# A change to a kernel

A Trainium2 kernel in raw Bass. Each change is traced through the code before it is run; then its result is given, and at the end why.

## The inputs

From the reference program:

~~~python
D_MODEL = 1024
BATCH = 1
SEQ = 256
DEPTH = 1
HEAD_DIM = 64
N_HEADS_MOBA = 8
N_HEADS_RWKV = 8
W_MOBA = N_HEADS_MOBA * HEAD_DIM
W_RWKV = N_HEADS_RWKV * HEAD_DIM
MOBA_BLOCK = 256
MOBA_TOPK = 3
Q_CHUNK = 32
NUM_BUCKETS = 32
MAX_DISTANCE = 1024
D_FF = 2816
DECAY_LORA = 64
AAA_LORA = 64
GATE_LORA = 160
RMS_EPS = 1e-6
GN_EPS = HEAD_DIM * 1e-5
IN_COLS = 3 * W_MOBA + 3 * W_RWKV + 2 * D_MODEL
kernel_name = "hybrid_moba_rwkv7_macaron"
_drawn_inputs = setup_inputs
def setup_inputs(seed: int = 0) -> dict:
    key = jax.random.key(seed)
    ks = iter(jax.random.split(key, 48))
    L, D = DEPTH, D_MODEL
    nrm = lambda shape, s: s * jax.random.normal(next(ks), shape, jnp.float32)
    uni = lambda shape, lo, hi: jax.random.uniform(next(ks), shape, jnp.float32, lo, hi)
    return {
        "x": jax.random.normal(next(ks), (BATCH, SEQ, D), jnp.float32),
        "rel_bias": nrm((NUM_BUCKETS, N_HEADS_MOBA), 0.1),
        "norm_ffn1": 1.0 + nrm((L, D), 0.05),
        "ffn1_gate": _dense(next(ks), (L, D, D_FF), D),
        "ffn1_up": _dense(next(ks), (L, D, D_FF), D),
        "ffn1_down": _dense(next(ks), (L, D_FF, D), D_FF),
        "norm_mix": 1.0 + nrm((L, D), 0.05),
        "w_in": _dense(next(ks), (L, D, IN_COLS), D),
        "mix_rkv": uni((L, 3, W_RWKV), 0.0, 1.0),
        "mix_wag": uni((L, 3, D), 0.0, 1.0),
        "w_lora_a": _dense(next(ks), (L, D, DECAY_LORA), D),
        "w_lora_b": _dense(next(ks), (L, DECAY_LORA, W_RWKV), DECAY_LORA, 0.1),
        "w0": uni((L, W_RWKV), -6.5, -1.5),
        "a_lora_a": _dense(next(ks), (L, D, AAA_LORA), D),
        "a_lora_b": _dense(next(ks), (L, AAA_LORA, W_RWKV), AAA_LORA, 0.1),
        "a0": nrm((L, W_RWKV), 0.1),
        "g_lora_a": _dense(next(ks), (L, D, GATE_LORA), D),
        "g_lora_b": _dense(next(ks), (L, GATE_LORA, W_RWKV), GATE_LORA),
        "k_k": 0.85 + nrm((L, W_RWKV), 0.05),
        "k_a": 1.0 + nrm((L, W_RWKV), 0.05),
        "r_k": nrm((L, N_HEADS_RWKV, HEAD_DIM), 0.1),
        "ln_x_w": 1.0 + nrm((L, W_RWKV), 0.05),
        "ln_x_b": nrm((L, W_RWKV), 0.02),
        "proj_a": _dense(next(ks), (L, W_MOBA, D), W_MOBA),
        "proj_b": _dense(next(ks), (L, W_RWKV, D), W_RWKV),
        "w_out": _dense(next(ks), (L, D, D), D),
        "norm_ffn2": 1.0 + nrm((L, D), 0.05),
        "ffn2_gate": _dense(next(ks), (L, D, D_FF), D),
        "ffn2_up": _dense(next(ks), (L, D, D_FF), D),
        "ffn2_down": _dense(next(ks), (L, D_FF, D), D_FF),
        "norm_final": 1.0 + nrm((D,), 0.05),
    }
def setup_inputs(seed=0):
    import zlib
    import numpy as np
    out = dict(_drawn_inputs(seed))
    spreads = {}
    factors = {'rel_bias': 6.669,
     'w_lora_a': 8.0,
     'w_lora_b': 8.0,
     'a_lora_a': 4.762,
     'a_lora_b': 4.783,
     'a0': 4.563,
     'k_k': 5.559,
     'k_a': 3.994,
     'ln_x_w': 4.118,
     'ln_x_b': 8.0,
     'norm_ffn2': 2.935}
    for name, (base, spread) in spreads.items():
        noise = np.random.default_rng([zlib.crc32(name.encode()), seed]).standard_normal(out[name].shape)
        drawn = base * np.exp(spread * noise) if base else spread * noise
        out[name] = __import__('jax').numpy.asarray(drawn.astype(out[name].dtype))
    for name, factor in factors.items():
        out[name] = (out[name] * factor).astype(out[name].dtype)
    return out
~~~

## The kernel

This version passes the check below. Parts that the changes do not touch are left out, as marked.

~~~python
from contextlib import ExitStack
import concourse.bass as bass
from concourse import mybir
import numpy as np
F32 = mybir.dt.float32
F32R = mybir.dt.float32r
ALU = mybir.AluOpType
ACT = mybir.ActivationFunctionType
P = 128
T = 256
D = 1024
KD = D // P
# ... lines 13 to 28 left out
NDOWN = len(KS) * D // W
# ... lines 30 to 36 left out
N_PROJ = N_GATE + 2 * D // W
N_OUT = N_PROJ + D // W
N_FFN2 = N_OUT + D // W
# ... lines 40 to 42 left out
for _name, _cols in (("norm_ffn1", KD), ("norm_mix", KD), ("norm_ffn2", KD), ("norm_final", KD),
                     ("mix_wag", 3 * KD), ("mix_rkv", 3 * HT), ("w0", HT), ("a0", HT), ("k_k", HT),
                     ("k_a", HT), ("r_k", HT), ("ln_x_w", HT), ("ln_x_b", HT)):
    VECS[_name] = (sum(c for _, c in VECS.values()), _cols)
NVEC = sum(c for _, c in VECS.values())
CONSTS = ("ident", "mean_d", "head_sum", "head_mean")
C_EPS = 2 * P
C_FIRST = C_EPS + 2
CCOL = {name: i * P + (2 if i >= 2 else 0) for i, name in enumerate(CONSTS)}
CHUNK = ("sui", "centre", "low_a", "low_r", "g2", "lev2", "lev4", "lev8", "lev16", "lev32")
KCOL = {name: len(CONSTS) * P + 2 + i * C for i, name in enumerate(CHUNK)}
# ... lines 54 to 57 left out
C_ALL = C_NEG + 384
def shape_constants():
# ... lines 60 to 63 left out
    mats = {
        "ident": eye, "mean_d": np.full((P, P), 1.0 / D),
# ... lines 66 to 87 left out
x_in0 x_in1 w0_mid w0_in w1_in vec_in first_in const_in gain1_in gain1_T gain1_ready vecT x_T x_loaded vec_ready
# ... lines 89 to 106 left out
final_T final_copied final_copied_act out_stored
""".split()
def trunk(nc, A, consts, out):
    bias_dram = nc.dram_tensor("bias_rows", (H, 16, 384), F32, kind="Internal").ap()
    with ExitStack() as ctx:
        def sb(name, shape, dt=F32, scope=ctx):
            return scope.enter_context(nc.sbuf_tensor(name, shape, dt))
        sg = {n: ctx.enter_context(nc.semaphore(n)) for n in SIGNALS}
        w_landed = [ctx.enter_context(nc.semaphore(f"w_landed{i}")) for i in range(2)]
        two = [ctx.enter_context(nc.psum_tensor(f"two{i}", [P, 2, 512], F32)) for i in range(4)]
        bank = [two[i // 2][:, i % 2] for i in range(8)]
# ... lines 118 to 121 left out
        cst = sb("cst", [P, C_ALL])
# ... lines 123 to 128 left out
        def mat(name):
            return cst[:, CCOL[name]:CCOL[name] + P]
        def inner(name):
            return cst[:, KCOL[name]:KCOL[name] + C].unsqueeze(1).to_broadcast([P, 2 * HT, C])
        def inner4(name):
            return cst[:, KCOL[name]:KCOL[name] + C].unsqueeze(1).unsqueeze(1).to_broadcast([P, 2, HT, C])
# ... lines 135 to 140 left out
        ident = mat("ident")
# ... lines 142 to 144 left out
        with ExitStack() as sc:
# ... lines 146 to 153 left out
            out_tok = sb("out_tok", [P, 2, D], scope=sc)
            x_tok = sb("x_tok", [P, 2, D], scope=sc)
            raw3 = h_f
            raw2 = out_tok[:].rearrange("p a d -> p (a d)").rearrange("p (c w) -> p c w", c=KD)
# ... lines 158 to 160 left out
        with ExitStack() as mix:
# ... lines 162 to 195 left out
            with ExitStack() as sc:
# ... lines 197 to 200 left out
                flat = out_tok[:].rearrange("p a d -> p (a d)")
# ... lines 202 to 216 left out
                bias = mb("bias", [P, H, T], scope=sc)
                lg = mb("lg", [P, 2, 3 * P], scope=sc)
                pt = mb("pt", [P, 2, 3 * P], scope=sc)
                stat = mb("stat", [P, H, 8], scope=sc)
                qk = mb("qk", [P, 2 * HT, T], scope=sc)
                va = AXX[:].rearrange("p a J j t -> p a (J j t)")[:, 2:4]
            with ExitStack() as sc:
                NA = mb("NA", [P, 2, 2, HT, C], scope=sc)
                KK = mb("KK", [P, 2, 2, HT, 2 * C], scope=sc)
                G = mb("G", [P, 2, 2, HT, C], scope=sc)
                state = mb("state", [P, 2, HT, C], scope=sc)
                gx = mb("gx", [P, HT, P], scope=sc)
                gs = mb("gs", [P, 2, 2 * H], scope=sc)
                BR = mb("BR", [P, 2, 2, 2, HT, C], scope=sc)
                RR, bct = BR[:, 0], BR[:, 1]
                kct = mb("kct", [P, 2, 2, HT, C], scope=sc)
                TT = vv[:].rearrange("p j t -> p (j t)").rearrange("p (J j s t) -> p s J j t", s=2, J=2, j=HT)
                TTs = vv[:].rearrange("p j t -> p (j t)").rearrange("p (J j a) -> p J j a", J=2, j=HT)
                IU = kkn[:].rearrange("p j t -> p (j t)").rearrange("p (s J j t) -> p s J j t", s=2, J=2, j=HT)
                ASa, ASx, rhf = TT, IU, G
            tokens_scope.close()
            with ExitStack() as sc:
                ybhi = mb("ybhi", [P, HT, T], F32R, scope=sc)
                yblo = mb("yblo", [P, HT, T], F32R, scope=sc)
                pa = mb("pa", [P, 2, 2, T], scope=sc)
                mg = mb("mg", [P, KD, T], scope=sc)
                mhi = mb("mhi", [P, KD, T], F32R, scope=sc)
                mlo = mb("mlo", [P, KD, T], F32R, scope=sc)
        NORM_BANKS = (2, 3)
        Y_BANKS = (0, 4)
# ... lines 247 to 252 stand in the diff
                  A["ffn2_gate"][0].rearrange("(c p) f -> p c f", p=P)]
        up_w = [A["ffn1_up"][0].rearrange("(c p) f -> p c f", p=P),
                A["ffn2_up"][0].rearrange("(c p) f -> p c f", p=P)]
        down_w = [A["ffn1_down"][0].rearrange("(c p) f -> p c f", p=P),
                  A["ffn2_down"][0].rearrange("(c p) f -> p c f", p=P)]
        w_in = A["w_in"][0].rearrange("(c p) f -> p c f", p=P)
        proj_w = [A["proj_a"][0].rearrange("(c p) f -> p c f", p=P),
                  A["proj_b"][0].rearrange("(c p) f -> p c f", p=P)]
# ... lines 261 to 266 stand in the diff
            src = (src if len(src.shape) == 1 else src.rearrange(flat)).rearrange("(c p) -> c p", p=P)
            engine.dma_start(vec_rows[at:at + cols, :], src).then_inc(signal, 16)
        block = ctx.enter_context(nc.Block())
        @block.sync
        def _(sp):
            def load(n, half, slot, src, kts=KD, first=0):
                if not isinstance(n, int) or n >= 2:
# ... lines 274 to 280 stand in the diff
            for f, base, down in FFN:
                if f == 0:
                    sp.dma_start(raw[0][:, 0:2], gate_w[0][:, 0:2, 0:W]).then_inc(w_landed[0], 16)
                    sp.dma_start(raw[0][:, 2:4], gate_w[0][:, 2:4, 0:W]).then_inc(sg["w0_mid"], 16)
                    sp.wait_ge(sg["x_in0"], 16)
                    sp.dma_start(raw[0][:, 4:KD], gate_w[0][:, 4:KD, 0:W]).then_inc(sg["w0_in"], 16)
                    sp.wait_ge(sg["x_in1"], 16)
                    sp.dma_start(raw[1][:, 0:4], up_w[0][:, 0:4, 0:W]).then_inc(sg["w1_in"], 16)
                    sp.wait_ge(w_landed[0], 16)
                    sp.dma_start(raw[1][:, 4:KD], up_w[0][:, 4:KD, 0:W]).then_inc(w_landed[1], 16)
                    sp.dma_start(raw2, gate_w[0][:, :, W:2 * W]).then_inc(w_landed[0], 16)
                    sp.dma_start(cst[:, C_FIRST:C_ALL], consts[:, C_FIRST:C_ALL]).then_inc(sg["const_in"], 16)
                    for name in list(VECS)[1:]:
                        vector_rows(sp, name, sg["vec_in"])
                    sp.dma_start(rel[:], A["rel_bias"]).then_inc(sg["vec_in"], 16)
                    sp.wait_ge(w_landed[1], 16)
                    sp.dma_start(raw3[:], up_w[0][:, :, W:2 * W]).then_inc(w_landed[1], 16)
                    sp.wait_ge(sg["lo_ready"], 1)
                    sp.wait_ge(w_landed[0], 32)
                    sp.dma_start(raw[0][:], gate_w[0][:, :, 2 * W:3 * W]).then_inc(w_landed[0], 16)
                    sp.wait_ge(sg["lo_ready"], 2)
                    sp.wait_ge(w_landed[1], 32)
                    sp.dma_start(raw[1][:], up_w[0][:, :, 2 * W:3 * W]).then_inc(w_landed[1], 16)
                else:
                    load(base, base // 2, 0, gate_w[f][:, :, 0:W])
                    load(base + 1, base // 2, 1, up_w[f][:, :, 0:W])
                with sp.Fori(1 if f else 3, NG) as i:
                    load(2 * i + base, None, 0, gate_w[f][:, :, bass.ts(i, W)])
                    load(2 * i + base + 1, None, 1, up_w[f][:, :, bass.ts(i, W)])
                with sp.Fori(0, D // W // 2) as jp:
                    for t in range(6):
                        k0 = sum(KS[:t % 3])
                        load(6 * jp + (down + t), None, t % 2,
                             down_w[f][:, k0:k0 + KS[t % 3], bass.ds(jp * (2 * W) + (t // 3) * W, W)], KS[t % 3])
                if f == 0:
                    with sp.Fori(0, 3 * WM // W // 2) as i:
                        for s in range(2):
                            load(2 * i + N_RKV + s, None, s,
                                 w_in[:, :, bass.ds(i * (2 * W) + (3 * WM + s * W), W)])
                    with sp.Fori(0, 3 * WM // W // 2) as i:
                        for s in range(2):
                            load(2 * i + N_QK + s, None, s, w_in[:, :, bass.ds(i * (2 * W) + s * W, W)])
                    with sp.Fori(0, 2 * D // W // 2) as i:
                        for s in range(2):
                            load(2 * i + N_GATE + s, None, s,
                                 w_in[:, :, bass.ds(i * (2 * W) + (6 * WM + s * W), W)])
                    for c in range(D // W):
                        s, cols = c % 2, slice(c * W, (c + 1) * W)
                        if c < 2:
                            sp.wait_ge(sg["lo_ready"], N_PROJ + c - 1)
                        else:
                            sp.wait_ge(sg["pa_lo"], c - 1)
                        sp.dma_start(raw[s][:, 0:HT], proj_w[0][:, :, cols]).then_inc(sg[f"pa_in{s}"], 16)
                        if c >= 2:
                            sp.wait_ge(sg["lo_ready"], N_PROJ + c - 1)
                        sp.dma_start(raw[s][:, HT:2 * HT], proj_w[1][:, :, cols]).then_inc(w_landed[s], 16)
                    with sp.Fori(0, D // W // 2) as i:
# ... lines 338 to 349 stand in the diff
        def _(pool):
            lora_a = [A[name][0].rearrange("(c p) n -> p c n", p=P) for name in ("w_lora_a", "a_lora_a", "g_lora_a")]
            pool.wait_ge(sg["first_in"], 16)
            for a in range(0, P, 32):
                for h in range(2):
                    one_hot = ident[a:a + 32, a + 16 * h:a + 16 * h + 1].to_broadcast([32, HD])
                    nc.gpsimd.tensor_copy(pick[a:a + 32, h * HD:(h + 1) * HD], one_hot).then_inc(sg["pick_ready"], 1)
            pool.wait_ge(sg["pick_ready"], 8)
            pool.wait_ge(sg["multiplied"], 1)
            nc.gpsimd.memset(lora_whi[:, :, 4 * P + 64:5 * P].bitcast(F32), 0.0).then_inc(sg["pads_zero"], 1)
            nc.gpsimd.memset(lora_wlo[:, :, 4 * P + 64:5 * P].bitcast(F32), 0.0).then_inc(sg["pads_zero"], 1)
            pool.wait_ge(sg["multiplied"], 3)
            pool.dma_start(s_wa[:, :, 0:DL], lora_a[0]).then_inc(sg["lora_a_in"], 16)
            pool.wait_ge(sg["multiplied"], 4)
            pool.dma_start(s_wa[:, :, DL:P], lora_a[1]).then_inc(sg["lora_a_in"], 16)
            for half in range(2):
                ks_ = slice(4 * half, 4 * half + 4)
                pool.wait_ge(sg["multiplied"], 5 + half)
                pool.dma_start(s_g[:, ks_], lora_a[2][:, ks_]).then_inc(sg["lora_a_in"], 16)
            pool.wait_ge(sg["multiplied"], 7)
            pool.wait_ge(sg["bias_row_sb"], 1)
            pool.dma_start(bias_dram, bias_sb[:].unsqueeze(1).to_broadcast([H, 16, 384])).then_inc(sg["bias_out"], 16)
            pool.wait_ge(sg["vec_ready"], 1)
            pool.wait_ge(sg["lora_a_in"], 64)
            for c in range(KD):
                nc.gpsimd.tensor_scalar(m_wa[:, c, 0:DL], s_wa[:, c, 0:DL], v("mix_wag", c), None,
                                        ALU.mult).then_inc(sg["lora_mix"], 1)
                nc.gpsimd.tensor_scalar(m_wa[:, c, DL:P], s_wa[:, c, DL:P], v("mix_wag", KD + c), None,
                                        ALU.mult).then_inc(sg["lora_mix"], 1)
# ... lines 379 to 421 left out
            for J in range(2):
                pool.wait_ge(sg["kk_raw"], 2 * J + 2)
                both = cst[:, KCOL["low_a"]:KCOL["low_a"] + 2 * C].unsqueeze(1).to_broadcast([P, 2 * HT, 2 * C])
# ... lines 425 to 450 left out
        def _(act):
# ... lines 452 to 471 left out
            def rms_root(q, cols=slice(0, T)):
                act.wait_ge(sg["mean_sq"], q)
                nc.scalar.activation(rstd[:, cols], bank[4][:, cols], ACT.Sqrt,
                                     bias=cst[:, C_EPS:C_EPS + 1]).then_inc(sg["rms_ready"], 1)
            def h_hi(q, j, dst):
# ... lines 477 to 483 left out
                for m in range(2):
                    src = x[:, 2 * j + m] if q else bank[X_BANKS[j]][:, m * T:(m + 1) * T]
                    last = nc.scalar.activation(dst[:, 2 * j + m], src, ACT.Identity, scale=v(GAINS[q], 2 * j + m))
# ... lines 487 to 498 left out
            def ffn(f, base, down):
                g0 = NG * f
                def body(i, nexts):
# ... lines 502 to 515 left out
                    nc.scalar.activation(hid_hi[:, bass.ds(i * 2, 2)], prod[:], ACT.Copy).then_inc(sg["hid_hi"], 1)
# ... lines 517 to 521 left out
                        lora_part_hi("mix", 24, slice(3 * P, 4 * P), m_g[1][:, :, 0:P], slice(4, KD))
                def nexts(i):
                    return [lambda s=s: hi(2 * i + (base + 2 + s), i + (base // 2 + 2), s) for s in range(2)]
                if f == 1:
                    rms_root(2)
                body(0, nexts(0) if f else [lambda: None, fourth_hi])
                if f == 0:
                    act.wait_ge(sg["vecT"], 1)
                    nc.scalar.activation(vec[:, KD:NVEC], bank[5][:, KD:NVEC], ACT.Copy).then_inc(sg["vec_ready"], 1)
                if f == 0:
                    for i in range(1, 8):
                        body(i, nexts(i))
                with act.Fori(1 if f else 8, NG - 1) as i:
                    body(i, nexts(i))
                body(NG - 1, [lambda s=s: hi(down + s, down // 2 + 1, s) for s in range(2)])
                if f == 0:
                    act.wait_ge(sg["vec_ready"], 1)
                for s in range(NDOWN):
                    if s == NDOWN - 1 and f == 0:
                        h_hi(1, 3, hhi_m)
                        square(1, 3)
                    if s + 2 < NDOWN:
                        hi(down + s + 2, (down + s + 2) // 2 + 1, s % 2, KS[(s + 2) % 3])
                    elif f == 0:
                        hi(down + s + 2, (down + s + 2) // 2 + 1, s % 2)
                    if s % 3 == 2 and s < NDOWN - 1 and f == 0:
                        h_hi(1, s // 3, hhi_m)
                        square(1, s // 3)
                    if s % 3 == 2 and s < NDOWN - 1 and f == 1:
# ... lines 551 to 556 stand in the diff
            act.wait_ge(sg["gain1_ready"], 1)
            for j in range(4):
                h_hi(0, j, hhi_f)
                first_hi(0, j)
            for j in range(4):
                act.wait_ge(sg[f"x_in{j // 2}"], 16)
                if j:
                    act.wait_ge(sg["first_norm"], j)
                nc.scalar.activation(prod[:].rearrange("p m t -> p (m t)"),
                                     x_tok[:, j % 2, j // 2 * (D // 2):(j // 2 + 1) * (D // 2)], ACT.Square,
                                     accum_out=tok[:, j:j + 1]).then_inc(sg["first_norm"], 1)
                if j < 3:
                    first_hi(1, j)
            act.wait_ge(sg["first_norm"], 5)
            nc.scalar.activation(tok[:, 6:8], tok[:, 4:6], ACT.Sqrt, bias=cst[:, C_EPS:C_EPS + 1],
                                 scale=1.0 / D).then_inc(sg["rms_ready"], 1)
            first_hi(1, 3)
            act.wait_ge(w_landed[0], 32)
            act.wait_ge(sg["multiplied"], 1)
            nc.scalar.activation(whi[0][:, 0:4], raw2[:, 0:4], ACT.Copy).then_inc(sg["first_hi"], 1)
            nc.scalar.activation(whi[0][:, 4:KD], raw2[:, 4:KD], ACT.Copy).then_inc(sg["hi_ready"], 1)
            act.wait_ge(sg["first_norm"], 8)
            nc.scalar.activation(rstd[:, 0:T], bank[4][:, 0:T], ACT.Copy).then_inc(sg["first_norm"], 1)
            nc.scalar.activation(idle[:, 0:1], idle[:, 0:1], ACT.Silu)
            ffn(0, N_FFN1, N_DOWN1)
            def weights_exp(h):
                act.wait_ge(sg["logits"], 2 * h + 2)
                for q, (lo_, hi_) in enumerate(((0, 2 * P), (2 * P, 3 * P))):
                    nc.scalar.activation(lg[:, h % 2, lo_:hi_], lg[:, h % 2, lo_:hi_], ACT.Exp,
# ... lines 586 to 690 left out
            def norm_root(J):
                act.wait_ge(sg["gvar"], J + 1)
                nc.scalar.activation(gs[:, J, 0:H], bank[NORM_BANKS[J]][:, 0:H], ACT.Sqrt,
                                     bias=cst[:, C_EPS + 1:C_EPS + 2]).then_inc(sg["gstd"], 1)
# ... lines 695 to 735 left out
            nc.scalar.activation(gs[:, 0, 0:2], cst[:, C_EPS:C_EPS + 2], ACT.Sqrt)
# ... lines 737 to 758 left out
            hi_half(2, 0)
            normed_hi(1)
            gate_sigmoid(6)
            gate_sigmoid(7)
            hi_half(3, 0)
            for c in range(4):
                if c < 2:
                    hi_half(c + 2, 1)
                if c >= 2:
                    hi_at(N_PROJ + c + 2)
                act.wait_ge(sg["merged"], c + 1)
                nc.scalar.activation(mhi[:, 2 * c:2 * c + 2], mg[:, 2 * c:2 * c + 2], ACT.Copy).then_inc(sg["m_hi"], 1)
            for c in range(3):
                hi_at(N_OUT + c + 2)
                h_hi(2, c, hhi_f)
                square(2, c)
            act.wait_ge(w_landed[1], 16 * landings(N_FFN2 + 1))
            act.wait_ge(sg["multiplied"], N_FFN2)
            nc.scalar.activation(whi[1][:, 0:4], raw[1][:, 0:4], ACT.Copy).then_inc(sg["first_hi"], 1)
            h_hi(2, 3, hhi_f)
            square(2, 3)
            nc.scalar.activation(whi[1][:, 4:KD], raw[1][:, 4:KD], ACT.Copy).then_inc(sg["hi_ready"], 1)
            ffn(1, N_FFN2, N_DOWN2)
            act.wait_ge(sg["x_ffn_odd"], 1)
            nc.scalar.activation(idle[:, 1:2], idle[:, 1:2], ACT.Sqrt)
            act.wait_ge(sg["x_ffn_even"], 1 + KD)
            nc.scalar.activation(prod[:, 0], x[:, KD - 2], ACT.Square).then_inc(sg["last_sq"], 1)
            act.wait_ge(sg["x_ffn_odd"], 1 + KD)
# ... lines 787 to 797 stand in the diff
            chain = [0]
            def link(ins):
                chain[0] += 1
                ins.then_inc(sg["dve_chain"], 1)
                dve.wait_ge(sg["dve_chain"], chain[0])
            def lo(n, slot, kts=KD):
                dve.wait_ge(sg["hi_ready"], n + 1)
                nc.vector.tensor_tensor(wlo[slot][:, 0:kts], raw[slot][:, 0:kts],
                                        whi[slot][:, 0:kts].bitcast(F32), ALU.subtract).then_inc(sg["lo_ready"], 1)
            def first_lo(n, i):
                if i == 3:
                    dve.wait_ge(sg["hi_ready"], n + 1)
                else:
                    dve.wait_ge(sg["first_hi"], 3 * n + i + 1)
                ks_ = slice(2 * i, 2 * i + 2)
                nc.vector.tensor_tensor(wlo[n][:, ks_], raw[n][:, ks_], whi[n][:, ks_].bitcast(F32), ALU.subtract)\
                    .then_inc(sg["lo_ready"] if i == 3 else sg["first_lo"], 1)
            def gained_lo(q, j):
                dve.wait_ge(sg["hhi_ready"], 4 * q + j + 1)
                hh, hl = (hhi_m, hlo_m) if q == 1 else (hhi_f, hlo_f)
                for m in range(2):
                    src = x[:, 2 * j + m] if q else bank[X_BANKS[j]][:, m * T:(m + 1) * T]
                    last = nc.vector.scalar_tensor_tensor(out=hl[:, 2 * j + m], in0=src, scalar=v(GAINS[q], 2 * j + m),
                                                          in1=hh[:, 2 * j + m].bitcast(F32), op0=ALU.mult,
                                                          op1=ALU.subtract)
                last.then_inc(sg["hlo_ready"], 1)
            def square_sum(q, c):
                dve.wait_ge(sg["sq_one"], 3 * (q - 1) + c)
                dve.wait_ge(sg["sq_sum"], 5 * q - 5 + c)
# ... lines 827 to 844 left out
            def ffn(f, base, down, third_lo=None):
                g0 = NG * f
                def body(i, nexts):
# ... lines 848 to 877 left out
                    nc.vector.tensor_tensor(hid_lo[:, bass.ds(i * 2, 2)], prod[:],
                                            hid_hi[:, bass.ds(i * 2, 2)].bitcast(F32),
# ... lines 880 to 902 left out
                if f == 0:
                    for i in range(1, 9):
                        body(i, nexts(i))
                        if i == 1:
                            dve.wait_ge(sg["bias_row"], 1)
                            nc.vector.tensor_tensor(bias_sb[:], bank[6][0:H, 0:384], cst[0:H, C_NEG:C_NEG + 384],
# ... lines 909 to 914 left out
                for s in range(NDOWN):
# ... lines 916 to 922 left out
                    if s % 3 == 1:
                        for m in range(2):
                            if m == 0:
                                dve.wait_ge(sg["down_first"], j + f * (D // W) + 1)
# ... lines 927 to 931 left out
                            if f == 1:
                                dve.wait_ge((sg["x_ffn_even"], sg["x_ffn_odd"])[m], j + f * (D // W) + 2)
# ... lines 934 to 959 left out
            for j in range(2):
                nc.vector.tensor_scalar(prod[:, 0, j * P:(j + 1) * P], ident, tok[:, 6 + j:7 + j], float(D),
# ... lines 962 to 1015 left out
            def logits(i):
# ... lines 1017 to 1021 left out
                for q, (at, keys) in enumerate(((0, 2 * P), (2 * P, P))):
# ... lines 1023 to 1036 left out
            for c in range(12):
# ... lines 1038 to 1076 left out
                if c == 8:
# ... lines 1078 to 1080 left out
                    for b in range(2):
                        bs = slice(64 * b, 64 * b + 64)
                        eye = cst[bs, C_SUI:C_SUI + C].unsqueeze(1).to_broadcast([64, HT, C])
# ... lines 1084 to 1267 left out
                    lo_half(c + 2, 1)
                if c == 2:
                    lo(N_PROJ + c + 2, c % 2)
                elif c == 3:
                    dve.wait_ge(sg["hi_ready"], N_PROJ + c + 3)
                    nc.vector.tensor_tensor(wlo[1][:, 0:4], raw[1][:, 0:4], whi[1][:, 0:4].bitcast(F32), ALU.subtract)
                dve.wait_ge(sg["m_hi"], c + 1)
                nc.vector.tensor_tensor(mlo[:, 2 * c:2 * c + 2], mg[:, 2 * c:2 * c + 2],
                                        mhi[:, 2 * c:2 * c + 2].bitcast(F32), ALU.subtract).then_inc(sg["m_lo"], 1)
            nc.vector.tensor_tensor(wlo[1][:, 4:KD], raw[1][:, 4:KD], whi[1][:, 4:KD].bitcast(F32), ALU.subtract)\
                .then_inc(sg["lo_ready"], 1)
            for c in range(4):
                dve.wait_ge(sg["multiplied"], N_OUT + c + 1)
                nc.vector.tensor_tensor(x[:, 2 * c:2 * c + 2], x[:, 2 * c:2 * c + 2], bank2(4 + c % 2),
                                        ALU.add).then_inc(sg["x_mix"], 1)
                dve.wait_ge(sg["x_mix"], c + 1)
                if c < 3:
                    lo(N_OUT + c + 2, c % 2)
                    gained_lo(2, c)
                    if c:
                        square_sum(2, c)
            dve.wait_ge(sg["first_hi"], 8)
            nc.vector.tensor_tensor(wlo[1][:, 0:4], raw[1][:, 0:4], whi[1][:, 0:4].bitcast(F32), ALU.subtract)\
                .then_inc(sg["first_lo"], 1)
            gained_lo(2, 3)
            square_sum(2, 3)
            halves_sum(9)
            dve.wait_ge(sg["hi_ready"], N_FFN2 + 2)
            nc.vector.tensor_tensor(wlo[1][:, 4:KD], raw[1][:, 4:KD], whi[1][:, 4:KD].bitcast(F32), ALU.subtract)\
# ... lines 1297 to 1305 stand in the diff
            mm = nc.tensor.matmul
            def part(dst, lhsT, rhs, start=False):
                return mm(dst, lhsT, rhs, start=start, stop=True, skip_group_check=True)
            def three(dst, slot, k_, cols, xh, xl, start, stop):
                mm(dst, whi[slot][:, k_, cols], xl, start=start, stop=False)
                mm(dst, wlo[slot][:, k_, cols], xh, start=False, stop=False)
                return mm(dst, whi[slot][:, k_, cols], xh, start=False, stop=stop)
            def strip(j):
                return slice(32 * j, 32 * j + 32)
            def mean_square(q):
                pe.wait_ge(sg["sq_sum"], 5 * q)
                if q == 1:
                    for j in range(2):
                        part(bank[4][:, T + j:T + j + 1], sqsum[:, 0, j * P:(j + 1) * P], mat("mean_d")[:, 0:1], j == 0)
                for j in range(4):
                    last = part(bank[4][strip(j), 0:T], mat("mean_d")[:, strip(j)], sqsum[:, 0], q != 1)
                last.then_inc(sg["mean_sq"], 1)
            def columns(dst, slot, hh, hl, q=None, ks=range(KD)):
                for m in range(2):
                    if q is not None and m == 1:
                        mean_square(q)
                    for c in ks:
                        if q is not None and m == 0 and c % 2 == 0:
                            pe.wait_ge(sg["hlo_ready"], 4 * q + c // 2 + 1)
                        last = three(dst[:, m * T:(m + 1) * T], slot, c, slice(m * P, (m + 1) * P),
                                     hh[:, c], hl[:, c], c == ks[0], c == ks[-1])
                return last
            def late_pair(dst, slot, hh, hl, signal, first):
# ... lines 1334 to 1341 left out
                            last = part(dst[:, m * T:(m + 1) * T], whi[slot][:, c, cols], hh[:, c])
                return last
            def first_chunk(n):
                s = n % 2
                for pair in range(4):
                    pe.wait_ge(sg["hlo_ready"], pair + 1)
                    if pair == (2 if n == 2 else 3):
                        pe.wait_ge(sg["lo_ready"], n + 1)
                    elif pair < 3:
                        pe.wait_ge(sg["first_lo"], 7 if n == 2 else 3 * n + pair + 1)
                    if n == 2 and pair == 0:
                        pe.wait_ge(sg["gate_taken"], 1)
                    if n == 1 and pair == 3:
                        pe.wait_ge(sg["first_norm"], 7)
                        for j in range(2):
                            last = part(bank[4][:, j * P:(j + 1) * P], mat("mean_d"), prod[:, 0, j * P:(j + 1) * P], j == 0)
                        last.then_inc(sg["first_norm"], 1)
                    for m in range(2):
                        for c in (2 * pair, 2 * pair + 1):
                            dst, cols = bank[s][:, m * T:(m + 1) * T], slice(m * P, (m + 1) * P)
                            part(dst, whi[s][:, c, cols], hlo_f[:, c], m + c == 0)
                            part(dst, wlo[s][:, c, cols], hhi_f[:, c])
                            last = part(dst, whi[s][:, c, cols], hhi_f[:, c])
                last.then_inc(sg["multiplied"], 1)
            def ffn(f, base, down, q):
                g0 = NG * f
                def chunk(i, s, q_=None, led=False):
                    pe.wait_ge(sg["lo_ready"], 2 * i + (base + 1 + s))
                    if not isinstance(i, int) or i + g0 > 0:
# ... lines 1371 to 1377 stand in the diff
                    first_chunk(1)
                    first_chunk(2)
                    pe.wait_ge(sg["vec_in"], 16 * len(VECS))
                    pe.wait_ge(sg["gain1_ready"], 1)
                    nc.tensor.transpose(bank[5][:, 0:NVEC], vec_rows[:], ident[0:NVEC, 0:NVEC]).then_inc(sg["vecT"], 1)
                    pe.wait_ge(sg["const_in"], 16)
                    pe.wait_ge(sg["x_loaded"], 4)
                    mm(bank[6][0:H, 0:384], rel[:], cst[0:NB, C_HOT:C_HOT + 384], start=True, stop=True)\
                        .then_inc(sg["bias_row"], 1)
                    chunk(1, 1, led=True)
                else:
                    pe.wait_ge(sg["lo_ready"], base + 1)
                    pe.wait_ge(sg["gate_taken"], g0)
                    late_pair(bank[0], 0, hhi_f, hlo_f, "hlo_ready", 4 * q + 1).then_inc(sg["multiplied"], 1)
                    pe.wait_ge(sg["first_lo"], 8)
                    pe.wait_ge(sg["up_taken"], g0)
                    mean_square(q)
                    for m in range(2):
                        for c in range(KD):
                            if m == 0 and c == 4:
                                pe.wait_ge(sg["lo_ready"], base + 2)
                            last = three(bank[1][:, m * T:(m + 1) * T], 1, c, slice(m * P, (m + 1) * P),
                                         hhi_f[:, c], hlo_f[:, c], c == 0, c == KD - 1)
                    last.then_inc(sg["multiplied"], 1)
                with pe.Fori(1 if f else 2, NG) as i:
                    chunk(i, 0)
                    chunk(i, 1)
                with pe.Fori(0, D // W // 2) as jp:
                    for t in range(6):
# ... lines 1407 to 1410 left out
                        for m in range(2):
                            if part_ == 0:
                                pe.wait_ge((sg["x_ffn_even"], sg["x_ffn_odd"])[m], 2 * jp + (f * (D // W) + half + 1))
# ... lines 1414 to 1425 left out
            pe.wait_ge(sg["first_in"], 16)
# ... lines 1427 to 1476 left out
            for b in range(2):
                last = part(bank[7][64 * b:64 * b + 64, T:2 * T], cst[0:2 * (GL - P), C_FOLD:C_HOT], sum_e[:, 0:T], True)
# ... lines 1479 to 1485 left out
            def head_sums(dst, src):
                for j in range(HT):
                    last = part(dst[strip(j), 0:T], mat("head_sum")[:, HD - 16:HD + 16], src[:, j], True)
                return last
            def spread(b, src):
                for j in range(HT):
                    last = part(bank[b + j][:], pick[strip(j)], src[strip(j)].rearrange("p s t -> p (s t)"), True)
# ... lines 1493 to 1504 left out
            for j in range(HT):
                last = part(bank[2 + j][:, 0:T], lgB1[strip(j)], tg1[strip(j)])
# ... lines 1507 to 1581 left out
            def gate_part(count):
                for _ in range(count):
                    c, piece = 16 + gate_pieces[0] // 16, gate_pieces[0] % 16
                    gate_pieces[0] += 1
                    m, k_, s = piece // KD, piece % KD, c % 2
                    if piece == 0:
# ... lines 1588 to 1592 left out
                    if piece == 15:
                        last.then_inc(sg["multiplied"], 1)
            def two_blocks(dst, src, J, j, rows):
                at = (J * HT + j) * C
                return nc.tensor.transpose(dst[:, at:at + C], src, cst[rows, C_SUI:C_SUI + C])
            def centred():
                for J, j, par, c, cols in cells():
                    last = part(spot((3, 5)[par], c ^ par, J, j), vv[halves(par), j, cols],
                                cst[halves(par), KCOL["centre"]:KCOL["centre"] + C], J + j == 0)
# ... lines 1602 to 1632 left out
            def norm_var(J):
                pe.wait_ge(sg["sq_even"], J + 1)
                pe.wait_ge(sg["sq_odd"], 2 * J + 2)
                for j in range(HT):
                    last = part(bank[NORM_BANKS[J]][:, 2 * j:2 * j + 2], tmp[:, j, J * P:(J + 1) * P],
                                mat("head_mean")[:, 0:P:HD], j == 0)
# ... lines 1639 to 1777 left out
                    for b in range(2):
                        last = part(y_spot(q % 2 ^ b, b, q // 2, j), start_of(q, b, j), rhf[halves(b), q % 2 ^ b, q // 2, j])
                last.then_inc(sg["y_done"], 1)
            pe.wait_ge(sg["rh_ready"], 4)
            y_inside(0)
            state_product(2)
            y_state(1)
            gate_part(2)
            assert gate_pieces[0] == 64
            pe.wait_ge(sg["rh_ready"], 6)
            y_inside(1)
            y_state(2)
            pe.wait_ge(sg["st_ready"], 4)
            norm_var(0)
            y_state(3)
            def proj_a(c, m):
                if m == 0:
                    pe.wait_ge(sg["pa_lo"], c + 1)
                if m == 0 and c >= 2:
                    pe.wait_ge(sg["pa_taken"], c - 1)
                s = c % 2
                for j in range(HT):
                    last = three(bank[PROJ_BANKS[s][0]][:, m * T:(m + 1) * T], s, j, slice(m * P, (m + 1) * P),
                                 yahi[:, j], yalo[:, j], j == 0, j == HT - 1)
                if m == 1:
                    last.then_inc(sg["proj_a"], 1)
            pe.wait_ge(sg["mix_taken"], 19)
            proj_a(0, 0)
            norm_spread(0)
# ... lines 1807 to 1812 stand in the diff
            pe.wait_ge(sg["mix_taken"], 20)
            for c in range(4):
                s = c % 2
                if c >= 2:
                    proj_a(c, 0)
                    proj_a(c, 1)
                pe.wait_ge(sg["lo_ready"], N_PROJ + c + 1)
                if c >= 2:
                    pe.wait_ge(sg["merged"], c - 1)
                for m in range(2):
                    for j in range(HT):
                        if c + m == 0 and j == 2:
                            pe.wait_ge(sg["yb_lo"], 4)
                        last = three(bank[PROJ_BANKS[s][1]][:, m * T:(m + 1) * T], s, HT + j, slice(m * P, (m + 1) * P),
                                     ybhi[:, j], yblo[:, j], j == 0, j == HT - 1)
                last.then_inc(sg["multiplied"], 1)
            for c in range(4):
                pe.wait_ge(sg["lo_ready"], N_OUT + c + 1)
                if c >= 2:
                    pe.wait_ge(sg["x_mix"], c - 1)
                if c == 0:
                    late_pair(bank[4], 0, mhi, mlo, "m_lo", 1).then_inc(sg["multiplied"], 1)
                    continue
                for m in range(2):
                    for k_ in range(KD):
                        last = three(bank[4 + c % 2][:, m * T:(m + 1) * T], c % 2, k_, slice(m * P, (m + 1) * P),
                                     mhi[:, k_], mlo[:, k_], k_ == 0, k_ == KD - 1)
                last.then_inc(sg["multiplied"], 1)
            ffn(1, N_FFN2, N_DOWN2, 2)
            def final(c):
                pe.wait_ge(sg["gained"], c + 1)
# ... lines 1844 to 1850 stand in the diff
                    last = part(bank[4][:, T + j:T + j + 1], total[:, j * P:(j + 1) * P], mat("mean_d")[:, 0:1],
                                first and j == 0)
                return last
            final(0)
            final(1)
            pe.wait_ge(sg["sq_sum"], 15)
            final_square(sqsum[:, 0], True)
            pe.wait_ge(sg["last_sq"], 2)
            final_square(prod[:, 1]).then_inc(sg["mean_sq"], 1)
            for c in range(2, KD):
                final(c)
_INS = ("x", "rel_bias", "norm_ffn1", "ffn1_gate", "ffn1_up", "ffn1_down", "norm_mix", "w_in", "mix_rkv",
        "mix_wag", "w_lora_a", "w_lora_b", "w0", "a_lora_a", "a_lora_b", "a0", "g_lora_a", "g_lora_b", "k_k",
        "k_a", "r_k", "ln_x_w", "ln_x_b", "proj_a", "proj_b", "w_out", "norm_ffn2", "ffn2_gate", "ffn2_up",
        "ffn2_down", "norm_final")
def kernel(**inputs):
    import concourse.bacc as bacc
    from concourse.bass_utils import run_bass_kernel_spmd
    nc = bacc.Bacc("TRN2", target_bir_lowering=False, num_devices=1)
    arrays, args = {}, {}
    for name in _INS:
        a = np.ascontiguousarray(inputs[name])
        arrays[f"in_{name}"] = a
        args[name] = nc.dram_tensor(f"in_{name}", a.shape, mybir.dt.from_np(a.dtype), kind="ExternalInput").ap()
    arrays["in_consts"] = shape_constants()
    consts = nc.dram_tensor("in_consts", (P, C_ALL), F32, kind="ExternalInput").ap()
    out = nc.dram_tensor("out_x", (1, T, D), F32, kind="ExternalOutput").ap()
    trunk(nc, args, consts, out)
    r = run_bass_kernel_spmd(nc, [arrays], core_ids=[0])
    return r.results[0]["out_x"]
~~~

## The check

Each version is built for the chip and then run in the instruction-level simulator with its race detector on. The run must end, and the outputs must be finite and agree with the reference within bounds. A version can fail by a data race, a semaphore race, a deadlock, NaN or inf, wrong values, a read of memory that it has not written, or a refusal by the build. The simulator fills memory that was never written with NaN and refuses most reads of bytes that still belong to an earlier tile.

## Change 1, to the kernel above

~~~diff
--- before.py
+++ after.py
@@ -247,6 +247,7 @@
         PROJ_BANKS = ((6, 7), (0, 1))
         FINAL = ((0, 1), (5, 6))
         X_BANKS = (2, 3, 6, 7)
+        PIECES = ((0, 2), (2, 4), (4, KD))
         yy = r
         GAINS = ("norm_ffn1", "norm_mix", "norm_ffn2", "norm_final")
         gate_w = [A["ffn1_gate"][0].rearrange("(c p) f -> p c f", p=P),
@@ -261,6 +262,8 @@
         w_out = A["w_out"][0].rearrange("(c p) f -> p c f", p=P)
         FFN = ((0, N_FFN1, N_DOWN1), (1, N_FFN2, N_DOWN2))
         NG = FF // W
+        def piece(j, c0, c1):
+            return bank[FINAL[c0 // 4][j]][:, c0 % 4 * P:(c0 % 4 + c1 - c0) * P]
         def vector_rows(engine, name, signal):
             (at, cols), src = VECS[name], A[name]
             flat = {1: "d -> d", 2: "l d -> (l d)", 3: "l a d -> (l a d)"}[len(src.shape)]
@@ -274,7 +277,6 @@
                     sp.wait_ge(sg["lo_ready"], n - 1)
                 sp.dma_start(raw[slot][:, first:first + kts], src).then_inc(w_landed[slot], 16)
             xs = A["x"][0].rearrange("(j p) d -> p j d", p=P)
-            sp.dma_start(cst[:, 0:C_FIRST], consts[:, 0:C_FIRST]).then_inc(sg["first_in"], 16)
             for half in range(2):
                 ds = slice(half * D // 2, (half + 1) * D // 2)
                 sp.dma_start(x_tok[:, :, ds], xs[:, :, ds]).then_inc(sg[f"x_in{half}"], 16)
@@ -338,12 +340,12 @@
                         for s in range(2):
                             load(2 * i + N_OUT + s, None, s, w_out[:, :, bass.ds(i * (2 * W) + s * W, W)])
             os = out[0].rearrange("(j p) d -> p j d", p=P)
-            for g in range(2):
-                for j in range(2 - g):
+            for g, (c0, c1) in enumerate(PIECES):
+                for j in range(1 if c1 == KD else 2):
                     sp.wait_ge((sg["final_copied"], sg["final_copied_act"])[j], g + 1)
-                    ds = slice(g * D // 2, (g + 1) * D // 2)
+                    ds = slice(c0 * P, c1 * P)
                     sp.dma_start(os[:, j, ds], out_tok[:, j, ds]).then_inc(sg["out_stored"], 16)
-            sp.wait_ge(sg["out_stored"], 4 * 16)
+            sp.wait_ge(sg["out_stored"], 2 * len(PIECES) * 16)
         def landings(n):
             return n // 2 + 1
         @block.gpsimd
@@ -551,6 +553,7 @@
                         act.wait_ge(sg["x_ffn_even"], 2 + D // W + s // 3)
                         act.wait_ge(sg["x_ffn_odd"], 2 + D // W + s // 3)
                         square(3, s // 3)
+            act.dma_start(cst[:, 0:C_FIRST], consts[:, 0:C_FIRST]).then_inc(sg["first_in"], 16)
             vector_rows(act, "norm_ffn1", sg["gain1_in"])
             act.wait_ge(sg["x_ffn_odd"], 1)
             nc.scalar.activation(idle[:, 0:1], idle[:, 0:1], ACT.Sqrt)
@@ -787,11 +790,11 @@
             nc.scalar.activation(prod[:, 1], x[:, KD - 1], ACT.Square).then_inc(sg["last_sq"], 1)
             rms_root(3, slice(T, T + 2))
             act.wait_ge(sg["rstd_ready"], 4)
-            for g in range(2):
+            for g, (c0, c1) in enumerate(PIECES):
                 act.wait_ge(sg["final_T"], g + 1)
-                nc.scalar.activation(out_tok[:, 1, g * 512:(g + 1) * 512], bank[FINAL[g][1]][:], ACT.Identity,
+                nc.scalar.activation(out_tok[:, 1, c0 * P:c1 * P], piece(1, c0, c1), ACT.Identity,
                                      scale=rstd[:, T + 1:T + 2]).then_inc(sg["final_copied_act"], 1)
-            act.wait_ge(sg["final_copied_act"], 2)
+            act.wait_ge(sg["final_copied_act"], len(PIECES))
             act.dma_start(out[0].rearrange("(j p) d -> p j d", p=P)[:, 1, D // 2:], out_tok[:, 1, D // 2:]).then_inc(sg["out_stored"], 16)
         @block.vector
         def _(dve):
@@ -1297,9 +1300,9 @@
                 .then_inc(sg["lo_ready"], 1)
             ffn(1, N_FFN2, N_DOWN2)
             inverse_rms(3, slice(T, T + 2))
-            for g in range(2):
+            for g, (c0, c1) in enumerate(PIECES):
                 dve.wait_ge(sg["final_T"], g + 1)
-                nc.vector.tensor_scalar(out_tok[:, 0, g * 512:(g + 1) * 512], bank[FINAL[g][0]][:],
+                nc.vector.tensor_scalar(out_tok[:, 0, c0 * P:c1 * P], piece(0, c0, c1),
                                         rstd[:, T:T + 1], None, ALU.mult).then_inc(sg["final_copied"], 1)
         @block.tensor
         def _(pe):
@@ -1371,7 +1374,7 @@
                         pe.wait_ge((sg["gate_taken"], sg["up_taken"])[s], i + g0)
                     if led:
                         for j in range(4):
-                            part(bank[7][strip(j), 0:T], mat("mean_d")[:, strip(j)], x[:, 0], True)
+                            part(bank[7][strip(j), 0:P], mat("mean_d")[:, strip(j)], x[:, 0, 0:P], True)
                     columns(bank[s], s, hhi_f, hlo_f, q_).then_inc(sg["multiplied"], 1)
                 if f == 0:
                     first_chunk(0)
@@ -1807,6 +1810,8 @@
             norm_var(1)
             proj_a(0, 1)
             norm_spread(1)
+            for j in range(4):
+                part(bank[1][strip(j), 0:T], mat("mean_d")[:, strip(j)], x[:, 0], True)
             proj_a(1, 0)
             proj_a(1, 1)
             pe.wait_ge(sg["yb_lo"], 3)
@@ -1844,7 +1849,7 @@
                 for j in range(2):
                     last = nc.tensor.transpose(bank[FINAL[c // 4][j]][:, c % 4 * P:(c % 4 + 1) * P],
                                                h_f[:, c, j * P:(j + 1) * P], ident)
-                if c % 4 == 3:
+                if c + 1 in [c1 for _, c1 in PIECES]:
                     last.then_inc(sg["final_T"], 1)
             def final_square(total, first=False):
                 for j in range(2):
~~~

### Trace

1. Hunks in order.
- `PIECES = ((0, 2), (2, 4), (4, KD))`: new constant.
- `piece(j, c0, c1)`: slice of `bank[FINAL[c0 // 4][j]]`.
- SP: the `cst[:, 0:C_FIRST]` load is removed.
- SP tail: three store groups, `out_stored` target `2 * len(PIECES) * 16`.
- ACT: the same `cst` load is issued there, on `first_in`.
- ACT tail: three copies into `out_tok[:, 1]`, then a wait for `final_copied_act` 3.
- DVE tail: three copies into `out_tok[:, 0]`.
- PE `led` dummy matmuls: 128 columns of bank 7 instead of 256.
- PE: four new dummy matmuls into `bank[1]` after `norm_spread(1)`.
- PE `final`: `final_T` is raised after c = 1, 3, 7.

2. Slices. `piece(j,0,2)` is `bank[FINAL[0][j]][:, 0:256]`, `piece(j,2,4)` is columns 256:512 of that same bank, and `piece(j,4,8)` is columns 0:512 of `bank[FINAL[1][j]]`. With `FINAL = ((0, 1), (5, 6))`, DVE reads banks 0, 0, 5 and ACT reads banks 1, 1, 6. The destinations are 0:256, 256:512 and 512:1024, equal in shape to the sources. Column placement agrees with `c % 4 * P` in `final`. Closed.

3. Counts. `c + 1 in [2, 4, 8]` raises `final_T` three times, and both readers wait for 1, 2, 3. SP stores for g = 0 two rows, g = 1 two rows, g = 2 one row (`1 if c1 == KD else 2`): five stores. ACT stores row 1 of `D // 2:`, the sixth. 6 * 16 = 96 = `2 * 3 * 16`. SP waits `final_copied` 1, 2, 3 and `final_copied_act` 1, 2. The ACT store waits for 3, so its 512:1024 range is written. No store is missing or doubled. Closed.

4. Moved load. Does any reader lose its order? PE and Pool still wait `first_in` 16, and exactly one DMA raises it. ACT itself uses `cst[:, C_EPS:C_EPS + 1]` as a bias after `gain1_ready` and `first_norm` 5; those depend on PE work that begins behind `pe.wait_ge(sg["first_in"], 16)`. The range 0:258 is disjoint from SP's `C_FIRST:C_ALL`. The ACT queue may issue a plain HWDGE load, as the Trainium skill states for SP and ACT. ACT waits on nothing printed between the block's definitions and this DMA. No cycle is seen.

5. `led` dummy. It writes bank 7, columns 0:128 per strip, reading `x[:, 0, 0:P]`, behind the existing `x_loaded` 4 wait. This is a subset of the earlier footprint with matching shape (32 by 128). Closed.

6. New dummy in `bank[1]`. Operands: `mean_d` and `x[:, 0]`, both SBUF F32, output four strips of 32 partitions by 256. Does it overwrite live data? `PROJ_BANKS = ((6, 7), (0, 1))`, so bank 1 is next written by the second projection of c = 1, with `j == 0` as start, so later sums begin afresh. The prior tenant is another matter: the second projection runs after `yb_lo` waits, while the dummy comes before them. `Y_BANKS = (0, 4)` and `NORM_BANKS = (2, 3)` do not name bank 1, but the body of `norm_spread` is left out, so its destination cannot be settled. This stays an open, unproven risk.

7. The final transposes again, now for ordering against the readers. PE order is `final(0)`, `final(1)`, the `sq_sum` 15 wait, `final_square`, the `last_sq` 2 wait, `final_square(prod[:, 1])` with `mean_sq`, then `for c in range(2, KD): final(c)`. With c = 1, `final_T` becomes 1 before `mean_sq`. After `mean_sq`, PE's only printed wait per c is `pe.wait_ge(sg["gained"], c + 1)`.

8. Reader side. `rms_root(3, ...)` on ACT waits `mean_sq`, takes a square root and raises `rms_ready`; DVE's `inverse_rms(3, ...)` produces `rstd`; ACT then waits `rstd_ready` 4. At that moment `final_T` has long been 1, so DVE starts `tensor_scalar` from bank 0 columns 0:256 and ACT starts its `activation` from bank 1 columns 0:256.

9. Question: can PE be writing banks 0 and 1 then? `final(2)` writes `bank[0][:, 256:384]` and `bank[1][:, 256:384]`; `final(3)` writes 384:512 of both. All are on 128 partitions, so every quadrant is shared with the readers. No wait on PE covers `final_copied` or `final_copied_act`; no reader wait covers c = 2 or 3 before piece 0. Could `gained` order them? `final` needs `gained` so that `h_f[:, c]` exists; its producer lines are left out. If the gains run before the root, PE runs beside the root and the copies. If they ran after the first copy they could close it, but the old sequence required `final_T` 1 after c = 3 before the first copy, so all of `gained` 1 to 4 was necessarily reached without any final copy done. Those producers are not altered, so `gained` cannot wait for the copy. The accesses are unordered.

10. Timing. Four transposes follow `mean_sq` at once, while the readers wait for an ACT square root, the DVE inverse and two semaphore hops. Overlap is plausible, not certain, in time; as an ordering question nothing separates them. Bytes are disjoint (0:256 against 256:512), so values would be right. The Trainium skill's PSUM page says, however, that engines must be kept apart by bank and quadrant, that a PE write with a VectorE or ScalarE read in one bank and quadrant raises `PSUM_COLLISION` even for disjoint columns, and that reads then return wrong data.

11. Contrast with the previous grouping: the copies of c = 0..3 waited until both banks were full, and PE went on in banks 5 and 6. The third piece keeps that property, because `final_T` 3 follows c = 7. The second piece does as well: `final_T` 2 follows c = 3 and later writes go to banks 5 and 6. Only piece 0 is exposed, on both banks.

12. Weighing. Counts, slices, the moved load and the stores close. The bank 1 dummy is unproven because of left-out lines. The strongest finding is step 9: reads of piece 0 in banks 0 and 1 beside `final(2)` and `final(3)` writing the same banks, with no semaphore between. Whether the detector reports disjoint columns of a bank leaves some doubt. The forecast is a data race in the form of a PSUM bank conflict.

Verdict before the run: it fails with a data race (chance of passing: 33 in 100).

### Result

The version failed with a data race.

~~~text
PsumBankConflict: PSUM bank conflict (core 0): Activation READ(two0) and the earlier PE WRITE(two0) both use PSUM bank 1, partitions 0-31, and nothing orders them: the earlier instruction is PE instruction #5646 and engine Activation is only synchronized with PE instructions through #5642.
Prior Instruction I-5838 :  PE Matmult out=[dt.float32@two0_set+896:[[1024, 128], [1, 128]]] in=[dt.float32@cst_set:[[1986, 128], [1, 128]], dt.float32@h_f_set+896:[[2048, 128], [1, 128]]] start_tensor_calc=True stop_tensor_calc=True is_transpose=True tile_size=(128, 128) tile_position=(0, 0)  update:S[final_T]++1
Current Instruction I-1161 : ACT Activation wait:S[final_T]>=1 out=[dt.float32@out_tok_set+1024:[[2048, 128], [1, 256]]] in=[dt.float32@two0_set+512:[[1024, 128], [1, 256]], 0, dt.float32@rstd_set+257:[[258, 128], [1, 1]], 0] func=ActivationFunctionType.Identity  update:S[final_copied_act]++1
~~~

## Trying a fix

Step 9 found it. PE #5646 is the transpose of `final(3)` (`h_f_set+896`, bank 1); the ACT read is piece 0 (`two0_set+512`, 256 columns), synchronized with PE only through #5642. Bank 0 has the same gap against DVE, so PE must wait for both copies before `final(2)`.

~~~diff
--- before.py
+++ after.py
@@ -1863,4 +1863,6 @@
             pe.wait_ge(sg["last_sq"], 2)
             final_square(prod[:, 1]).then_inc(sg["mean_sq"], 1)
+            pe.wait_ge(sg["final_copied"], 1)
+            pe.wait_ge(sg["final_copied_act"], 1)
             for c in range(2, KD):
                 final(c)
~~~

Both reads of piece 0 now finish before PE writes banks 0 and 1 again; piece 1 is read while PE writes banks 5 and 6. No cycle is apparent: the copies need `final_T` 1 and `mean_sq`, both raised before the new waits. Later increments of each copy semaphore come from the same engine. The remaining risk is a hidden second fault, such as the dummy in bank 1, though execution already passed it. Chance of passing: 91 in 100.

The patched version passed the check.

The run confirms that the two waits order both piece 0 copies before `final(2)`; the patched version was not run on a chip. It cures the fault and keeps every hunk of the change. "PE must wait" is too strong: other banks for piece 0 would also do. It gives up the overlap of the later transposes, those into banks 5 and 6 included, with the root and first copies. The moved load and the bank 1 dummy passed together with it, and no run tested either alone.

## Why change 1 failed

The rule that decides the case, in the message and the Trainium skill's PSUM page, is that accesses by two engines to one PSUM bank and quadrant must be ordered, even for disjoint columns. Before the change `final_T` first rose at c = 3, after the last write to banks 0 and 1, and the later transposes went to banks 5 and 6. By that page a chip is harmed when the accesses overlap: `PSUM_COLLISION` and wrong read data.

The trace in hindsight. Step 9 decided it, and the message confirms it for bank 1 on ACT; the same gap on DVE in bank 0 follows from the code.

Step 4's claim that the bias reads "depend on PE work" behind `first_in` rests on left-out producers of `gain1_ready` and the fifth `first_norm`. Step 6 left the bank 1 dummy open because `norm_spread` is left out. The patched version keeps both the moved load and that dummy, and in its pass the checker reports neither. Step 12's doubt about disjoint columns is settled too: the checker reports the bank.

Step 10's "values would be right" holds for the bytes alone, and the step itself goes on to limit it by the collision rule.

To carry over. When a copy out of PSUM is split so that it starts earlier, check every PE write to the same bank and quadrant, even at other columns: either the copy waits for that write, or the write waits for the copy.
